# A change to a kernel

A Trainium2 kernel in raw Bass. Each change is traced through the code before it is run; then its result is given, and at the end why.

## The inputs

From the reference program:

~~~python
D_MODEL = 1024
BATCH = 1
SEQ = 512
DEPTH = 1
CHUNK = 64
QBLK = 128
A_QBLK = CHUNK
HEAD_DIM = 64
A_HEADS = 8
A_DIM = A_HEADS * HEAD_DIM
IDX_HEADS = 8
IDX_DIM = 64
TOPK_MAX = 256
B_HEADS = 8
B_DIM = B_HEADS * HEAD_DIM
C_HEADS = 4
C_HEAD_DIM = 128
C_DIM = C_HEADS * C_HEAD_DIM
N_MEM = 256
N_BRANCH = 3
D_FF = ((8 * D_MODEL // 3 + 255) // 256) * 256
REL_BUCKETS = 32
REL_MAX_DIST = 128
EPS = 1e-6
SPLIT_SIZES = (A_DIM, A_DIM, A_DIM, IDX_HEADS * IDX_DIM, IDX_DIM, IDX_HEADS,
               B_DIM, B_DIM, B_DIM, C_DIM, N_BRANCH * D_MODEL)
N_IN = sum(SPLIT_SIZES)
DEPTH_2 = 2
N_A = DEPTH_2 // 2
N_B = DEPTH_2 - N_A
PLE_DIM = 256
ROPE_THETA = 10000.0
A_HEADS_2 = 4
A_DQK = 128
A_DV = 256
A_QK = A_HEADS_2 * A_DQK
A_VW = A_HEADS_2 * A_DV
A_CONV = 4
A_CHUNK = 64
A_COLS = 2 * A_QK + 3 * A_VW + 2 * A_HEADS_2
B_KV_HEADS = 4
B_HD = 128
DILATED_GROUPS = ((128, 1), (512, 4), (2048, 16))
B_GROUPS = len(DILATED_GROUPS)
B_QW = B_GROUPS * B_KV_HEADS * B_HD
def setup_inputs(seed=0):
    out = dict(first_inputs(seed))
    for name, value in second_inputs(seed + 1).items():
        if name != "x":
            out[name + "_2"] = value
    return out
def setup_inputs(seed=0):
    import zlib
    import numpy as np
    out = dict(_drawn_inputs(seed))
    spreads = {}
    factors = {'b_gate': 8.0,
     'g_mem': 8.0,
     'g_mix_post': 3.319,
     'g_ffn_pre': 3.147,
     'g_ffn_post': 4.719,
     'hnorm_a_2': 3.598,
     'norm_kv_2': 8.0,
     'knorm_2': 8.0,
     'norm_b_2': 8.0,
     'qnorm_b_2': 8.0,
     'ple_norm_2': 7.307}
    for name, (base, spread) in spreads.items():
        noise = np.random.default_rng([zlib.crc32(name.encode()), seed]).standard_normal(out[name].shape)
        drawn = base * np.exp(spread * noise) if base else spread * noise
        out[name] = __import__('jax').numpy.asarray(drawn.astype(out[name].dtype))
    for name, factor in factors.items():
        out[name] = (out[name] * factor).astype(out[name].dtype)
    return out
~~~

## The kernel

This version passes the check below. Parts that the changes do not touch are left out, as marked.

~~~python
from contextlib import ExitStack
import math
import numpy as np
import concourse.bass as bass
from concourse import mybir
F32 = mybir.dt.float32
F32R = mybir.dt.float32r
ALU = mybir.AluOpType
ACT = mybir.ActivationFunctionType
AX_X = mybir.AxisListType.X
ds = bass.ds
P = 128
S = 512
# ... lines 14 to 23 left out
BUCKETS = 32
SPAN = 640
# ... lines 26 to 74 left out
SQ = {n: i for i, n in enumerate(["ident", "ntri", "nones", "bmask", "mmask", "adm"])}
TILE_AT = [0, 512, 1024, 896]
TILE_N = [512, 384, 256, 128]
PACK = 1280
ROW_AT = [0, 128, 384, 768]
def constants():
    p, f = np.arange(P)[:, None], np.arange(P)[None, :]
    sq = np.zeros((P, len(SQ), P), np.float32)
    sq[:, SQ["ident"]] = p == f
    sq[:, SQ["ntri"]] = -1.0 * (p >= f)
    sq[:, SQ["nones"]] = -1.0
    sq[:, SQ["bmask"]] = p < f
    sq[:, SQ["mmask"]] = np.where(p <= f, 0.0, NEG)
    sq[:, SQ["adm"]] = np.where((p < 64) & (f >= 64), FILL, 0.0)
    rel = (np.arange(SPAN) - 511).astype(np.int32)
    n = np.abs(rel)
    ratio = np.log(np.maximum(n, 1).astype(np.float32) / np.float32(8)) / np.float32(math.log(16)) * np.float32(8)
    large = np.minimum(8 + ratio.astype(np.float32).astype(np.int32), 15)
    bucket = np.where(rel > 0, 16, 0) + np.where(n < 8, n, large)
    onehot = (np.arange(BUCKETS)[:, None] == bucket[None, ::-1]).astype(np.float32)
    inv = np.float32(10000.0) ** (-np.arange(0, 128, 2, dtype=np.float32) / np.float32(128))
    ang = np.arange(S, dtype=np.float32)[:, None] * inv[None, :]
    rope = np.stack([np.cos(ang), np.sin(ang)], 1).astype(np.float32)
    q, k = p, np.arange(4 * P)[None, :] - 3 * P
    dil = np.zeros((P, 256 + 512 + 512), np.float32)
    dist = q - k
# ... lines 101 to 111 stand in the diff
LAG_T, LAG_OUT = 3, 4
BESIDE_C = [("iq", 0, 0, 5), ("iq", 1, 5, 8), ("aqk", 0, 13, 7)]
BESIDE_A = [("bqk", s, 8 * s, 8) for s in range(4)]
SCORE_STEPS = [6, 7, 8, 9, 10, 11, 14, 15, 16, 17, 18, 19]
IK_W = 72
def in_step(beside, step):
    return [(stage, s, b, k) for stage, s, first, steps in beside for b in range(2) for k in range(KD)
            if first + (KD * b + k) * steps // (2 * KD) == step]
def slabs_begun(beside, step):
    return [p[:2] for p in in_step(beside, step - 1) if p[2:] == (0, 0)]
def slabs_finished(beside, step):
    return [p[:2] for p in in_step(beside, step - 1) if p[2:] == (1, KD - 1)]
def score_pairs(step):
    return [(j, j // 3, 1 + j % 3) for j, at_step in enumerate(SCORE_STEPS) if at_step == step]
def score_bank(j):
    return 2 if j < 6 else 0
def word_of(u):
    return 4 * (u % 4)
def at(base, i, o, unroll=2):
    return base + o + unroll * i, (base + o) % 2, (base + o) // 2 + unroll // 2 * i
def over_slabs(eng, stage, body, first=0, count=None, unroll=2):
    n = COUNT[stage] - first if count is None else count
    full = n // unroll if n > unroll else 0
    if full:
        with eng.Fori(0, full) as i:
            for s in range(unroll):
                body(i, first + s, first + s + unroll * i)
    for s in range(full * unroll, n):
        body(0, first + s, first + s)
def build(nc, A):
    ctx = ExitStack()
    with ctx:
        _program(nc, A, ctx)
def _program(nc, A, ctx):
    SB0 = 16512
    ARENA = 115
    def place(name, kib, words, dtype=F32, parts=P):
        return nc.alloc_sbuf_tensor_at(name, [parts, words], dtype, offset=SB0 + int(kib * 1024))
    def arena(name, kib, words, dtype=F32, parts=P):
        return place(name, ARENA + kib, words, dtype, parts)
    def sem(name):
        return ctx.enter_context(nc.semaphore(name))
    resid = place("resid", 0, NT * D)
    R3 = resid[:].rearrange("p (t d) -> p t d", t=NT)
    raw = place("raw", 16, 2 * SLAB)
    w_hi = place("w_hi", 32, 2 * SLAB, F32R)
    w_lo = place("w_lo", 48, 2 * SLAB, F32R)
    h_hi = place("h_hi", 64, KD * S, F32R)
    h_lo = place("h_lo", 80, KD * S, F32R)
# ... lines 161 to 167 stand in the diff
    def small(name, words):
        t = place(name, SMALL[0], words)
        SMALL[0] += -(-words * 4 // 32) * 32 / 1024
        assert SMALL[0] <= ARENA
        return t
    NN = len(NORMS)
    sumsq = small("sumsq", NN * NT * 4)
    meansq = small("meansq", NN * NT)
    rstd = small("rstd", NN * NT)
    half_neg = small("half_neg", 16)
    iw = small("iw", NT * 8)
    negmax = small("negmax", 16)
    total = small("total", 16)
    inverse = small("inverse", 16)
    gate_bias = small("gate_bias", 2)
    a_col = small("a_col", 16)
    em_col = small("em_col", 16)
    den = small("den", 16)
    den_inv = small("den_inv", 16)
    head_ss = small("head_ss", 16)
    head_ms = small("head_ms", 16)
    head_rs = small("head_rs", 16)
    top8 = small("top8", 24)
    def const(name):
        return sq[:, SQ[name] * P:(SQ[name] + 1) * P]
    ROW = NT * D
# ... lines 194 to 212 left out
    sums_r = place("sums_r", 103.5, 2 * P, F32R)
    aqkT = arena("aqkT", 32, 8 * S)
    ya_hi, ya_lo = arena("ya_hi", 32, 4 * S, F32R), arena("ya_lo", 40, 4 * S, F32R)
    av = arena("av", 58, NT * HALF)
    onehot = arena("onehot", 54, SPAN, parts=BUCKETS)
    rel_sb = arena("rel_sb", 57, 8, parts=BUCKETS)
    bias_row = arena("bias_row", 60, SPAN, parts=8)
    bias = arena("bias", 66, 8 * S)
    offset = [arena(f"offset{a}", 53 + 2 * a, S) for a in range(2)]
    prob = [arena(f"prob{a}", 82 + 2 * a, S) for a in range(4)]
    probT = [place(f"probT{a}", 99.5 + 2 * a, S) for a in range(2)]
    merged_hi, merged_lo = arena("merged_hi", 48, KD * S, F32R), arena("merged_lo", 64, KD * S, F32R)
    gate = [arena(f"gate{a}", 80 + 2 * a, S) for a in range(2)]
    term, summed = arena("term", 84, S), arena("summed", 86, S)
    rows_out = arena("rows_out", 0, ROW)
    f_hi, f_lo = arena("f_hi", 0, NF * S, F32R), arena("f_lo", 44, NF * S, F32R)
    ff_sig, ff_prod = arena("ff_sig", 88, S), arena("ff_prod", 90, S)
    y_hi, y_lo = [ya_hi, yb_hi, yc_hi], [ya_lo, yb_lo, yc_lo]
    qk2T = arena("qk2T", 0, KD * S)
    V1W = 257
    v1 = arena("v1", 16, NT * 4 * V1W)
    o2, z2 = arena("o2", 33, ROW), arena("z2", 49, ROW)
    conv = [arena(f"conv{a}", 65 + 2 * a, S) for a in range(2)]
    convsig = [arena(f"convsig{a}", 69 + 2 * a, S) for a in range(2)]
    decay = [arena("decay0", 65, PACK), place("decay1", 80, PACK)]
# ... lines 238 to 243 stand in the diff
    pT_hi, pT_lo = place("pT_hi", 68, 2 * S, F32R), place("pT_lo", 72, 2 * S, F32R)
    hk_hi, hk_lo = arena("hk_hi", 0, KD * S, F32R), arena("hk_lo", 16, KD * S, F32R)
    xs_b = arena("xs_b", 48, ROW)
    k3, v3 = arena("k3", 40, NT * HALF), arena("v3", 32, NT * HALF)
    k3T, z3T = arena("k3T", 24, 4 * S), arena("z3T", 40, 4 * S)
    q3 = [arena(f"q3{g}", 48 + 8 * g, NT * HALF) for g in range(3)]
    q3T = arena("q3T", 0, 12 * S)
    rope_gc, rope_gs = arena("rope_gc", 72, NT * P), arena("rope_gs", 74, NT * P)
    rope_u = [arena("rope_u0", 76, HALF), arena("rope_u1", 82, HALF)]
    rope_sq = arena("rope_sq", 84, NT * HALF)
    p_rows2 = arena("p_rows2", 78, NT * 256)
    pT2_hi, pT2_lo = arena("pT2_hi", 48, 2 * S, F32R), arena("pT2_lo", 52, 2 * S, F32R)
    prob3 = [arena(f"prob3{a}", 64 + 6 * a, 3 * S) for a in range(4)]
    prob3T = [place(f"prob3T{a}", 80 + 2 * a, S) for a in range(2)]
    prob_y = place("prob_y", 84, S)
    y3_hi, y3_lo = place("y3_hi", 64, 4 * S, F32R), place("y3_lo", 72, 4 * S, F32R)
# ... lines 260 to 269 stand in the diff
    raw_init = sem("raw_init")
    t_done, t_hi, t_lo = sem("transposed"), sem("transposed_hi"), sem("transposed_lo")
    n_sq, n_ms, n_rs, n_xs = sem("norm_sumsq"), sem("norm_meansq"), sem("norm_rstd"), sem("norm_scaled")
    r_tile, r_cols, tile_done = sem("resid_tile_updated"), sem("resid_cols_updated"), sem("whole_tile_done")
    chain_v, chain_a = sem("vector_chain"), sem("scalar_chain")
    col_made, bias_mm, bias_row_made = sem("col_made"), sem("bias_mm"), sem("bias_row_made")
    x_mm, x_relu, x_acc = sem("index_mm"), sem("index_relu"), sem("index_acc")
    at_log, at_neg, at_exp, at_norm = sem("logits"), sem("logits_negated"), sem("exponents"), sem("probs")
    at_tr, at_trc, at_out, at_hi, at_lo = (sem(n) for n in ("probs_T", "probs_T_copied", "attn_out", "attn_hi", "attn_lo"))
    selected = sem("selected")
    sums_made, st_sl = sem("sums_constants"), sem("stick_sp_lo")
    at_y = sem("attn_bank_read")
    mask_made, offset_made = sem("masks_made"), sem("offset_made")
    st_z, st_ln, st_sp, st_r, st_a, st_am, st_pv, st_hi, st_lo = (sem(n) for n in (
        "stick_z", "stick_ln", "stick_sp", "stick_r", "stick_a", "stick_masked", "stick_pv", "stick_hi", "stick_lo"))
    cv, cv_sig = sem("conv_done"), sem("conv_sig")
    merge_step, ffn_step = sem("merge_step"), sem("ffn_step")
    lo_merged, lo_ffn, cv_mul = sem("merged_lo_made"), sem("ffn_lo_made"), sem("conv_first_silu")
    iw_T, iw_made = sem("index_weights_T"), sem("index_weights")
    m_abs, m_rows, m_colT, m_cols = (sem(n) for n in ("gate_rows_ln", "gate_rows", "gate_cols_T", "gate_cols"))
    m_s, m_e, m_em, m_w, m_out, m_h, m_ss, m_ms, m_rs, m_y = (sem(n) for n in (
        "mlstm_s", "mlstm_decay", "mlstm_masked", "mlstm_w", "mlstm_out", "mlstm_h", "mlstm_ss", "mlstm_ms", "mlstm_rs", "mlstm_y"))
    v1_ones = sem("v1_ones")
    rp_pow = sem("rope_k_pow")
    rp_sq, rp_ms, rp_rs, rp_done, rp_T, rp_Tc = (sem(n) for n in (
        "rope_squares", "rope_ms", "rope_rs", "rope_done", "rope_T", "rope_T_copied"))
    w_sum = sem("window_sums")
    iq_lo = sem("first_index_query_lo")
    seam_lo, rows_made = sem("seam_slab_lo_piece"), sem("projected_rows_gained")
    first_lo = sem("first_slabs_lo")
    out_done = sem("out_done")
# ... lines 301 to 310 left out
    def diagonals(buf):
        return [buf[:, 0:1024].rearrange("p (t c) -> p t c", t=2)[:, :, 0:P],
                buf[:, TILE_AT[3]:TILE_AT[3] + 2 * P].rearrange("p (t c) -> p t c", t=2)]
# ... lines 314 to 319 left out
    def _(sp):
        for t in range(2):
            sp.dma_start(mem_rows[:, t * D:(t + 1) * D], A["mem"][t * P:(t + 1) * P, :]).then_inc(ld_mem[t], 16)
        sp.dma_start(sq[:], A["c_sq"]).then_inc(ld_const, 16)
# ... lines 324 to 409 left out
    def _(pool):
# ... lines 411 to 515 left out
        for h in range(4):
            pool.wait_ge(m_e, h + 1)
            keep_causal(decay[h % 2], m_em, False)
# ... lines 519 to 557 left out
    def _(pe):
        def mm(out, lhsT, rhs, start, stop, **kw):
            return pe.matmul(out, lhsT, rhs, start=start, stop=stop, **kw)
        def mm3(out, l_hi, l_lo, r_hi, r_lo, start, stop):
            mm(out, l_hi, r_hi, start, False)
            mm(out, l_hi, r_lo, False, False)
            return mm(out, l_lo, r_hi, False, stop)
# ... lines 565 to 617 left out
        def gemm_T(stage, x_hi, x_lo, kt=KD, tok=S, first=0, count=None, after=None, whole=True):
# ... lines 619 to 630 left out
        def gemm_wide(stage, c, x_hi, x_lo, half, kt=KD, ready=None, bank_free=None, between=None, after_tile=None):
# ... lines 632 to 654 left out
        def gemm_rows(stage, x_hi, x_lo, kt=KD, tok=S, width=256, first=0, count=None, after=None, between=None, whole=True):
# ... lines 656 to 676 left out
        mm(banks[0:8, 2, 0:512], rel_sb[:], onehot[:, 0:512], True, True)
        mm(banks[0:8, 3, 0:SPAN - 512], rel_sb[:], onehot[:, 512:SPAN], True, True).then_inc(bias_mm, 1)
# ... lines 679 to 725 left out
        for step in range(16 + LAG_OUT):
            if step < 16:
                h, t = divmod(step, 4)
                attn_logits(U_C + step, lambda u: mm(banks[:, 4 + u % 2, 0:N_MEM], cqT[:, h * S + t * P:h * S + (t + 1) * P],
# ... lines 730 to 733 left out
            if step >= LAG_OUT:
# ... lines 735 to 741 left out
                for m in range(2):
                    ins = mm(banks[:, 7, t * P:(t + 1) * P], mv[:, m * HALF + h * P:m * HALF + (h + 1) * P],
# ... lines 744 to 750 left out
            for j, pair, t in score_pairs(step):
# ... lines 752 to 755 left out
                for b in range(2):
                    rows = slice(64 * b, 64 * b + 64)
                    mm(banks[:, score_bank(j) + b, 0:(t + 1) * P], iqT[rows, pair * S + t * P:pair * S + (t + 1) * P],
# ... lines 759 to 767 left out
        def pair_logits(n):
            pe.wait_ge(at_neg, U_A + n)
            for m in (n, n + 1):
# ... lines 771 to 773 left out
                mm(banks[:, 4 + m % 2, 0:w], aqkT[rows, (h // 2) * S + t * P:(h // 2) * S + (t + 1) * P],
                   aqkT[rows, (4 + h // 2) * S:(4 + h // 2) * S + w], True, True).then_inc(at_log, 1)
        def pair_outputs(n):
# ... lines 777 to 780 left out
            for kt in range(t + 1):
                for b in range(2):
                    h = 2 * pair + b
                    ins = mm(banks[64 * b:64 * b + 64, 7, t * P:(t + 1) * P], av[:, kt * HALF + h * 64:kt * HALF + (h + 1) * 64],
# ... lines 785 to 805 left out
        def stick_tiles(h):
            return [flat[:, stick_at(h) + TILE_AT[kt]:stick_at(h) + TILE_AT[kt] + TILE_N[kt]] for kt in range(NT)]
        def stick_z_mm(h, tiles):
            rows = slice(64 * (h % 2), 64 * (h % 2) + 64)
            for kt in tiles:
                ins = mm(stick_tiles(h)[kt], bqkT[rows, (4 + h // 2) * S + kt * P:(4 + h // 2) * S + (kt + 1) * P],
                         bqkT[rows, (h // 2) * S + kt * P:(h // 2 + 1) * S], kt != 3, False, skip_group_check=True)
            ins.then_inc(st_z, 1)
        def stick_sums(h, part, pairs):
            for jt, kt in pairs:
                off = (kt - jt) * P
                ins = mm(stick_tiles(h)[jt][:, off:], sums_r[:, 0:P] if jt == kt else sums_r[:, P:2 * P],
                         part[:, TILE_AT[kt]:TILE_AT[kt] + TILE_N[kt]], False, part is sp_lo and kt == NT - 1, skip_group_check=True)
            return ins
        def stick_pair(p):
# ... lines 821 to 823 left out
            for kt in range(NT):
                for b in range(2):
                    h = 2 * p + b
                    ins = mm(banks[64 * b:64 * b + 64, p % 2, kt * P:], bv[:, kt * HALF + h * 64:kt * HALF + (h + 1) * 64],
                             stick_a[h % 4][:, TILE_AT[kt]:TILE_AT[kt] + TILE_N[kt]], kt == 0, kt == NT - 1, skip_group_check=True)
# ... lines 829 to 942 left out
        by_halves("ffn", [(2 * slots[s], 2, ffn_weights(slots[s]), pieces_in("ffn_in", s, 3 * s + 1, in_turn)) for s in range(2)])
        body_ffn(0, 2, 2, pieces_in("ffn_in", 2, 7, [(0, 0), (0, 4), (1, 0), (1, 4)]))
        over_slabs(pe, "ffn_in", body_ffn, 3, NF - 3)
        gemm_whole("ffn_out", f_hi, f_lo, lambda k: pe.wait_ge(lo_ffn, k + 1))
        def gate_row_weights(w, b, k):
            return slot_of(w, BASE["gt2"] % 2)[:, k * P:(k + 1) * P]
        def qk_weights(w, b, k):
            return slot_of(w, BASE["qk2"] % 2)[:, k * 256 + b * P:k * 256 + (b + 1) * P]
        by_halves("a2", [(2 * (BASE["gt2"] % 2), 1, gate_row_weights, pieces_in("gt2", 0, 10, [(0, 0), (0, 4)])),
                         (2 * (BASE["qk2"] % 2), 2, qk_weights, pieces_in("qk2", 0, 11, [(0, 0), (0, 2), (0, 4), (0, 6)]))])
        qk_pieces = pieces_in("qk2", 1, 14, [(0, 0), (0, 2), (0, 4), (0, 6)])
        gemm_T("qk2", h_hi, h_lo, first=1, count=3, after=lambda k: qk_pieces(0, k), whole=False)
        gemm_wide("v2", 0, h_hi, h_lo, 1)
        wait_emptied(EV_A["v2"], EV_V["v2"])
        gemm_wide("v2", 1, h_hi, h_lo, 0)
        for c in range(2):
            wait_emptied(EV_A["v2"] + 2 * (c + 1), EV_V["v2"] + 2 * (c + 1))
            gemm_wide("o2", c, h_hi, h_lo, 1 - c)
        for c in range(2):
            pe.wait_ge(ev_a, EV_A["o2"] + 4 * (c + 1))
            gemm_wide("z2", c, h_hi, h_lo, 1 - c)
        pe.wait_ge(m_rows, 2)
        pe.wait_ge(ev_v, EV_V["z2"] + 4)
        for n, row in enumerate((a_row, em_row)):
            for t in range(NT):
                ins = pe.transpose(banks[:, 6, 16 * n + 4 * t:16 * n + 4 * t + 4], row[:, t * P:(t + 1) * P], const("ident")[0:4, 0:4])
# ... lines 969 to 981 stand in the diff
                    ins = mm(flat[:, TILE_AT[kt]:TILE_AT[kt] + TILE_N[kt]], qk2T[:, (4 + h) * S + kt * P:(4 + h) * S + (kt + 1) * P],
                             qk2T[:, h * S + kt * P:(h + 1) * S], kt != 3, kt in (0, 2, 3), skip_group_check=True)
                ins.then_inc(m_s, 1)
            if step >= 1:
                h = step - 1
                if step == 1:
                    pe.wait_ge(m_cols, 2)
                if step == 4:
                    pe.wait_ge(m_w, 4)
                    transposes("y2", rows_of(o2), 2)
                for t in range(NT):
                    if h:
                        pe.wait_ge(m_h, 4 * (h - 1) + t + 1)
                    for kt in range(t + 1):
                        off = TILE_AT[kt] + (t - kt) * P
                        ins = mm(banks[:, 4 + t, 0:V1W], wts[h % 2][:, off:off + P], v1[:, (4 * kt + h) * V1W:(4 * kt + h + 1) * V1W], kt == 0, kt == t)
                    ins.then_inc(m_out, 1)
                    if (step, t) == (4, 2):
                        transposes("y2", rows_of(o2), 2, first=2)
        def rest_of_y2():
            pe.wait_ge(m_h, 16)
            pe.wait_ge(ld_p, 16)
            transposes("p0", lambda t: p_rows[:, t * 256:(t + 1) * 256], 2)
            transposes("y2b", rows_of(o2), 4, first=4)
        gemm_wide("wout2", 0, y2_hi, y2_lo, 0, ready=lambda k: pe.wait_ge(t_lo, TR["y2" if k < 4 else "y2b"] + k + 1), between=rest_of_y2)
# ... lines 1007 to 1073 left out
        def d_logits(u):
            h, t = divmod(u - U_D, 4)
            n = (t + 1) * P
            for w in range(3):
                k0 = max(0, n - 256) if w == 0 else 0
                c0 = 256 if (w, t) == (0, 3) else 0
                ins = mm(banks[:, 3 * (u % 2) + w, c0:c0 + n - k0], q3T[:, (4 * w + h) * S + t * P:(4 * w + h) * S + (t + 1) * P],
                         k3T[:, h * S + k0:h * S + n], True, True)
            return ins
        for step in range(16 + LAG_OUT):
# ... lines 1084 to 1090 left out
            if step >= LAG_OUT:
# ... lines 1092 to 1096 left out
                for kt in range(t + 1):
                    ins = mm(banks[:, 7, t * P:(t + 1) * P], v3[:, kt * HALF + h * P:kt * HALF + (h + 1) * P],
# ... lines 1099 to 1115 left out
    def _(act):
# ... lines 1117 to 1122 left out
        act.dma_start(onehot[:], A["c_onehot"]).then_inc(ld_onehot, 16)
        links = [0]
        def link(ins):
            links[0] += 1
            ins.then_inc(chain_a, 1)
            act.wait_ge(chain_a, links[0])
# ... lines 1129 to 1203 left out
        def exponents(u, buf, n):
            act.wait_ge(at_neg, u + 1)
            act.activation(buf[:, 0:n], buf[:, 0:n], ACT.Exp, bias=negmax[:, word_of(u):word_of(u) + 1], scale=-1.0,
# ... lines 1207 to 1210 left out
                act.wait_ge(at_out, u - 1)
            act.activation(dst[:, 0:n], banks[:, 6, 0:n], ACT.Copy).then_inc(at_trc, 1)
        U_C, U_A, U_D = 0, 16, 48
        for t in range(2):
            act.wait_ge(ld_mem[t], 16)
            squares("mem", t, mem_rows[:, t * D:(t + 1) * D])
        act.wait_ge(slab_in[0], 32)
        act.activation(slot_of(w_hi, 0), slot_of(raw, 0), ACT.Copy).then_inc(hi_made, 1)
        act.wait_ge(col_made, 2)
        transposed_hi("mem", KD, V_GAIN["mem"], memT_hi, N_MEM)
        split_hi(0, "mk", 0)
        act.wait_ge(bias_row_made, 1)
        act.dma_start(scratch.ap(), bias_row[:]).then_inc(bias_out, 16)
        for t in range(NT):
            act.wait_ge(ld_x[t // 2], 16)
            squares("x", t, R3[:, t])
        each_slab("mk", to_T(mkT, N_MEM), split_first=False)
        split_hi(0, "mv", 0)
        act.wait_ge(slab_used, BASE["mv"] + 1)
        to_rows(mv, HALF, 2)(0, 0, 0, BASE["mv"] % 2)
        transposed_hi("x", 4, V_GAIN["x"], h_hi)
        split_hi(0, "mv", 1)
        transposed_hi("x", KD, V_GAIN["x"], h_hi, first=4)
        act.wait_ge(slab_used, BASE["mv"] + 2)
        to_rows(mv, HALF, 2)(0, 1, 1, (BASE["mv"] + 1) % 2)
# ... lines 1236 to 1242 stand in the diff
        def beside(slabs, step, empty):
            for stage, s in slabs_finished(slabs, step):
                act.wait_ge(slab_used, BASE[stage] + s + 1)
                empty[stage, s](0, s, s, (BASE[stage] + s) % 2)
            for stage, s in slabs_begun(slabs, step):
                split_hi(0, stage, s)
        def index_keys(i, s, j, slot):
            act.activation(ikT[0:64, :], banks[0:64, 2 * slot, :], ACT.Copy)
            act.activation(ikT[64:128, :], banks[0:64, 2 * slot, :], ACT.Copy).then_inc(ev_a, 1)
        def index_relus(step):
            for j, pair, t in score_pairs(step):
                act.wait_ge(x_mm, 2 * j + 2)
                if j >= 2:
                    act.wait_ge(x_acc, 2 * j - 2)
                for b in range(2):
                    at_ = 2 * (j % 2) + b
                    act.activation(relu[:, at_ * S:at_ * S + (t + 1) * P], banks[:, score_bank(j) + b, 0:(t + 1) * P], ACT.Relu,
                                   scale=0.125).then_inc(x_relu, 1)
        each_slab("ik", index_keys)
        empty_c = {("iq", 0): to_T(iqT), ("iq", 1): to_T(iqT), ("aqk", 0): to_T(aqkT, scale=0.125)}
        for step in range(16 + LAG_OUT):
            index_relus(step - 1)
            if 0 <= step - LAG_T < 16:
                u = U_C + step - LAG_T
                copy_probs(u, probT[u % 2], N_MEM)
# ... lines 1268 to 1301 left out
        for step in range(8 + 2):
            if step < 8:
# ... lines 1304 to 1311 left out
                for n, c in enumerate((LATER, FIRST)):
                    act.wait_ge(chain_a, made[n])
                    made[n] = chained(act.activation(e[:, c], e[:, c], ACT.Exp, scale=-1.0))
# ... lines 1315 to 1317 left out
            if 1 <= step <= 8:
                h = step - 1
                for n, c in enumerate((LATER, FIRST)):
                    act.wait_ge(st_r, 2 * h + n + 1)
                    act.activation(stick_a[h % 4][:, c], flat[:, stick_at(h) + c.start:stick_at(h) + c.stop], ACT.Exp).then_inc(st_a, 1)
# ... lines 1323 to 1333 left out
        act.dma_start(dil[:], A["c_dil"]).then_inc(ld_late, 16)
# ... lines 1335 to 1379 left out
        act.dma_start(gain_row[:], A["g_ffn_post"].partition_broadcast(P)).then_inc(ld_gain, 16)
# ... lines 1381 to 1390 left out
        each_slab("ffn_out", None, 0, COUNT["ffn_out"] - 1)
        projection_squares("ffn_out", "fpost", "a2", "a2", lambda: split_hi(0, "ffn_out", COUNT["ffn_out"] - 1), lambda: split_hi(0, "gt2", 0))
        act.wait_ge(ev_v, EV_V["gt2"])
        act.dma_start(gain_row[:, 0:P], A["knorm_2"].partition_broadcast(P)).then_inc(ld_gain, 16)
        act.dma_start(gain_row[:, P:2 * P], A["qnorm_b_2"].partition_broadcast(P)).then_inc(ld_gain, 16)
        def conv_sigmoid(i, s, j, slot):
            act.wait_ge(cv, 2 * j + 1)
            act.activation(convsig[0][:], conv[0][:], ACT.Sigmoid).then_inc(cv_sig, 1)
            act.wait_ge(cv, 2 * j + 2)
            act.activation(convsig[1][:], conv[1][:], ACT.Sigmoid).then_inc(ev_a, 1)
        act.wait_ge(slab_used, BASE["qk2"])
        split_hi(0, "qk2", 0)
        act.wait_ge(m_rows, 1)
        link(act.activation(nf_row[:], f_row[:], ACT.Abs))
        link(act.activation(nf_row[:], nf_row[:], ACT.Exp, scale=-1.0))
        act.activation(nf_row[:], nf_row[:], ACT.Ln, bias=1.0).then_inc(m_abs, 1)
        for s in range(COUNT["qk2"]):
            if s + 1 < COUNT["qk2"]:
                split_hi(0, "qk2", s + 1)
            else:
                split_hi(0, "v2", 0)
            conv_sigmoid(0, s, s, (BASE["qk2"] + s) % 2)
        rows_v = v1[:].rearrange("p (t h c) -> p t h c", t=NT, h=4)
        for c in range(2):
            split_group("v2", c, c > 0)
            for t in (0, 2):
# ... lines 1417 to 1425 stand in the diff
        act.wait_ge(slab_used, BASE["wout2"])
        load_p(0)
        act.wait_ge(m_cols, 1)
        act.activation(em_col[:], em_col[:], ACT.Exp).then_inc(m_cols, 1)
# ... lines 1430 to 1440 stand in the diff
                    split_hi(0, "wout2", 0)
            if step >= 2:
                h = step - 2
                if h:
                    act.wait_ge(m_ss, h)
                for t in range(NT):
                    act.wait_ge(m_h, 4 * h + t + 1)
                    ins = act.activation(junk[:, 256 * t:256 * t + 256], o2[:, t * D + h * 256:t * D + (h + 1) * 256], ACT.Square,
                                         accum_out=head_ss[:, 4 * h + t:4 * h + t + 1])
                    if (step, t) == (5, 2):
                        transposed_hi("y2", 4, V_HEAD, y2_hi, first=2)
                ins.then_inc(m_ss, 1)
            if step == 4:
                transposed_hi("y2", 2, V_HEAD, y2_hi)
        act.wait_ge(m_ss, 4)
        transposed_hi("p0", 2, None, pT_hi)
        transposed_hi("y2b", KD, V_HEAD, y2_hi, first=4)
        def gated_addition(out_stage, g_name, gate_stage, plain_stage, cols_before, next_norm):
            for c in range(2):
                split_group(out_stage, c, False)
                for t in range(NT):
                    act.wait_ge(ev_v, EV_V[out_stage] + 4 * c + t + 1)
                    square_columns(g_name, c, t)
            split_hi(0, plain_stage, 0)
            for t in range(NT):
                wait_tile(act, plain_stage, t)
# ... lines 1467 to 1543 left out
        for step in range(16 + LAG_OUT):
# ... lines 1545 to 1547 left out
            if step < 16:
# ... lines 1549 to 1555 left out
                act.activation(packed, packed, ACT.Exp, bias=negmax[:, least:least + 1], scale=-1.0,
# ... lines 1557 to 1559 left out
    def _(dve):
        links = [0]
        def link(ins):
            links[0] += 1
            ins.then_inc(chain_v, 1)
            dve.wait_ge(chain_v, links[0])
# ... lines 1566 to 1589 left out
        def mean_squares(norm, tiles=NT, first=0):
# ... lines 1591 to 1595 left out
            link(dve.tensor_reduce(meansq[:, c], pieces, AX_X, ALU.add))
# ... lines 1597 to 1619 left out
        def normalise(u, buf, n):
            dve.wait_ge(at_exp, u + 1)
            b = word_of(u)
            link(dve.reciprocal(inverse[:, b:b + 1], total[:, b:b + 1]))
# ... lines 1624 to 1693 left out
        link(ins)
# ... lines 1695 to 1739 left out
        dve.tensor_copy(sums_r[:], sq[:, SQ["ntri"] * P:(SQ["ntri"] + 2) * P]).then_inc(sums_made, 1)
        for step in range(8 + 2):
            for n, c in enumerate((LATER, FIRST)) if step < 8 else ():
# ... lines 1743 to 1746 left out
                link(dve.scalar_tensor_tensor(out=sp_raw[:, c], in0=flat[:, at_z + c.start:at_z + c.stop], scalar=0.0,
                                              in1=stick_a[step % 4][:, c], op0=ALU.max, op1=ALU.add))
                if n == 0:
                    d = sp_raw[:, TILE_AT[1]:TILE_AT[1] + P]
                    dve.tensor_tensor(d, d, const("bmask"), ALU.mult)
                    d = sp_raw[:, TILE_AT[3]:TILE_AT[3] + 2 * P].rearrange("p (t c) -> p t c", t=2)
                    link(dve.tensor_tensor(d, d, const("bmask").unsqueeze(1).broadcast_to([P, 2, P]), ALU.mult))
                else:
                    d = sp_raw[:, 0:P]
                    link(dve.tensor_tensor(d, d, const("bmask"), ALU.mult))
# ... lines 1757 to 1855 left out
        dve.tensor_scalar(f_row[:], f_row[:], gate_bias[0:4, 1:2], None, ALU.add).then_inc(m_rows, 1)
        for s in range(COUNT["qk2"]):
            slot = (BASE["qk2"] + s) % 2
            dve.wait_ge(slab_used, BASE["qk2"] + s + 1)
            for b in range(2):
                f, bank, acc = 2 * s + b, banks[:, 2 * slot + b, :], conv[b]
                tap = lambda j: col[:, V_CONV + KD * j + f:V_CONV + KD * j + f + 1]
                link(dve.tensor_scalar(acc[:], bank, tap(3), None, ALU.mult))
                for d in (1, 2, 3):
                    ins = dve.scalar_tensor_tensor(out=acc[:, d:], in0=bank[:, 0:S - d], scalar=tap(3 - d), in1=acc[:, d:],
                                                   op0=ALU.mult, op1=ALU.add)
                    if d < 3:
                        link(ins)
# ... lines 1869 to 1874 left out
                    dve.wait_ge(ev_a, EV_A["qk2"] + s + 1)
                dve.scalar_tensor_tensor(out=qk2T[:, f * S:(f + 1) * S], in0=conv[b][:], scalar=1.0 if f < 4 else 128.0 ** -0.5,
                                         in1=convsig[b][:], op0=ALU.mult, op1=ALU.mult).then_inc(ev_v if b else cv_mul, 1)
            dve.wait_ge(cv_mul, s + 1)
            dve.wait_ge(ev_v, EV_V["qk2"] + s + 1)
        dve.wait_ge(m_abs, 1)
        link(dve.tensor_scalar(f_row[:], f_row[:], -1.0, 0.0, ALU.mult, ALU.max))
        link(dve.tensor_tensor(nf_row[:], f_row[:], nf_row[:], ALU.add))
        link(dve.tensor_tensor_scan(f_row[:], nf_row[:], nf_row[:], 0.0, ALU.add, ALU.max))
        link(dve.tensor_tensor(a_row[:], i_row[:], f_row[:], ALU.add))
        link(dve.tensor_tensor_scan(m_row[:], a_row[:], a_row[:], 0.0, ALU.max, ALU.max))
        dve.tensor_tensor(em_row[:], f_row[:], m_row[:], ALU.subtract).then_inc(m_rows, 1)
        rows_v = v1[:].rearrange("p (t h c) -> p t h c", t=NT, h=4)
        for c in range(2):
            for t in (1, 3):
                wait_tile(dve, "v2", t, c)
                dve.tensor_copy(rows_v[:, t, 2 * c:2 * c + 2, 0:256], banks[:, 4 * (1 - c) + t, :].rearrange("p (h c) -> p h c", h=2)).then_inc(ev_v, 1)
        for c in range(2):
            for t in range(NT):
                dve.wait_ge(ev_a, EV_A["z2"] + 4 * c + t + 1)
                part = z2[:, t * D + 512 * c:t * D + 512 * c + 512]
                dve.tensor_tensor(part, banks[:, 4 * (1 - c) + t, :], part, ALU.mult).then_inc(ev_v, 1)
        dve.wait_ge(m_colT, 1)
        dve.tensor_copy(em_col[:], banks[:, 6, 16:32])
        dve.tensor_copy(a_col[:], banks[:, 6, 0:16]).then_inc(m_cols, 1)
        for step in range(4 + 2):
# ... lines 1901 to 1907 stand in the diff
            if step >= 2:
                h = step - 2
                dve.wait_ge(m_ss, h + 1)
                c = slice(4 * h, 4 * h + 4)
                dve.tensor_scalar(head_ms[:, c], head_ss[:, c], 1.0 / 256, EPS, ALU.mult, ALU.add).then_inc(m_ms, 1)
            if step == 4:
# ... lines 1914 to 1926 stand in the diff
                        transposed_lo("y2", 4, V_HEAD, y2_hi, y2_lo, first=2)
            if step >= 2:
                h = step - 2
                dve.wait_ge(m_rs, h + 1)
                for t in range(NT):
                    c = slice(t * D + h * 256, t * D + (h + 1) * 256)
                    ins = dve.scalar_tensor_tensor(out=o2[:, c], in0=o2[:, c], scalar=head_rs[:, 4 * h + t:4 * h + t + 1], in1=z2[:, c],
                                                   op0=ALU.mult, op1=ALU.mult)
                ins.then_inc(m_y, 1)
        transposed_lo("p0", 2, None, pT_hi, pT_lo)
        transposed_lo("y2b", KD, V_HEAD, y2_hi, y2_lo, first=4)
        def gated_addition(out_stage, g_name, gate_stage, plain_stage):
            for c in range(2):
                for t in range(NT):
                    part = R3[:, t, 512 * c:512 * c + 512]
                    wait_tile(dve, out_stage, t, c)
                    dve.tensor_tensor(part, banks[:, 4 * c + t, :], part, ALU.add).then_inc(ev_v, 1)
            dve.wait_ge(ev_v, EV_V[plain_stage])
            scaled_rows(g_name, mean_squares(g_name), resid, xs)
            for t in range(NT):
                wait_tile(dve, plain_stage, t)
                dve.tensor_copy(ple_proj[:, t * D + 512:(t + 1) * D], banks[:, 2 * t + 1, :]).then_inc(ev_v, 1)
            transposed_lo(g_name, KD, V_GAIN[g_name], h_hi, h_lo)
            dve.wait_ge(ev_v, EV_V[plain_stage] + 4)
            gates, proj = (b[:].rearrange("p (t d) -> p t d", t=NT) for b in (ple_gate, ple_proj))
            for j in range(2 * NT):
# ... lines 1953 to 1956 left out
                link(dve.tensor_tensor(gates[:, t, c], gates[:, t, c], proj[:, t, c], ALU.mult))
# ... lines 1958 to 1963 left out
        def rope_tables(gain):
            cos_sin = rope[:].rearrange("p (t s c) -> p t s c", t=NT, s=2)
            gains = gain_row[:, gain:gain + P].rearrange("p (s c) -> p s c", s=2)
            gc, gs = (b[:].rearrange("p (t s c) -> p t s c", t=NT, s=2) for b in (rope_gc, rope_gs))
            for half in range(2):
                cos, sin = cos_sin[:, :, 0, :], cos_sin[:, :, 1, :]
                own, other = (gains[:, s, :].unsqueeze(1).broadcast_to([P, NT, 64]) for s in (half, 1 - half))
                dve.tensor_tensor(gc[:, :, half, :], cos, own, ALU.mult)
                ins = dve.scalar_tensor_tensor(out=gs[:, :, half, :], in0=sin, scalar=1.0 if half else -1.0, in1=other,
                                               op0=ALU.mult, op1=ALU.mult)
            link(ins)
        def rope_rows(group):
            dst = k3 if group == 0 else q3[group - 1]
            half = 0 if group == 0 else (group + 1) % 2
            for t in range(NT):
                bank, turned = banks[:, 4 * half + t, :], rope_u[t % 2]
                x = bank.rearrange("p (h c) -> p h c", h=4)
                u = turned[:].rearrange("p (h c) -> p h c", h=4)
                gc = rope_gc[:, t * P:(t + 1) * P].unsqueeze(1).broadcast_to([P, 4, P])
                gs = [rope_gs[:, t * P + 64 * k:t * P + 64 * k + 64].unsqueeze(1).broadcast_to([P, 4, 64]) for k in range(2)]
                dve.wait_ge(rp_sq, 4 * group + t + 1)
                dve.tensor_tensor(u[:, :, 0:64], x[:, :, 64:128], gs[0], ALU.mult)
                link(dve.tensor_tensor(u[:, :, 64:128], x[:, :, 0:64], gs[1], ALU.mult))
                link(dve.tensor_tensor(x, x, gc, ALU.mult))
                dve.tensor_tensor(dst[:, t * HALF:(t + 1) * HALF], bank, turned[:], ALU.add).then_inc(ev_v, 1)
                ins = dve.tensor_reduce(head_ss[:, 4 * t:4 * t + 4], rope_sq[:, t * HALF:(t + 1) * HALF].rearrange("p (h c) -> p h c", h=4),
                                        AX_X, ALU.add)
# ... lines 1991 to 1997 stand in the diff
        rope_tables(P)
        transposed_lo("b3", KD, V_GAIN["b3"], h_hi, h_lo)
        for t in (1, 3):
            wait_tile(dve, "kv3", t, 1)
            dve.tensor_scalar(v3[:, t * HALF:(t + 1) * HALF], banks[:, 4 + t, :], root_of("kv3", t), None, ALU.mult).then_inc(ev_v, 1)
        rope_rows(1)
        rope_rows(2)
        transposed_lo("p1", 2, None, pT2_hi, pT2_lo)
        rope_rows(3)
        for s in range(COUNT["z3"]):
            dve.wait_ge(ev_a, EV_A["z3"] + s + 1)
            part = z3T[:, 2 * s * S:2 * (s + 1) * S]
            dve.tensor_tensor(part, flat[:, 2048 + 1024 * s:3072 + 1024 * s], part, ALU.mult).then_inc(ev_v, 1)
        dve.wait_ge(rp_Tc, 16)
        for step in range(16 + LAG_OUT):
            if step < 16:
                u, t = U_D + step, step % 4
                n = (t + 1) * P
                n0 = min(n, 256)
                b = word_of(u)
                dve.wait_ge(at_log, u + 1)
                dve.wait_ge(at_tr, u - 3)
                buf, b0 = prob3[u % 4], 3 * (u % 2)
                if t == 3:
                    parts = [(buf[:, 256:256 + 1280], flat[:, b0 * 512 + 256:b0 * 512 + 1536], dil[:])]
                elif t == 2:
                    parts = [(buf[:, S - 256:S], banks[:, b0, 0:256], dil[:, 0:256]),
                             (buf[:, S:S + 2 * n].rearrange("p (w c) -> p w c", w=2), banks[:, b0 + 1:b0 + 3, 0:n],
                              dil[:, 256:].rearrange("p (w c) -> p w c", w=2)[:, :, S - n:S])]
                else:
                    parts = [(buf[:, S - n:S + 2 * n].rearrange("p (w c) -> p w c", w=3), banks[:, b0:b0 + 3, 0:n],
                              dil[:].rearrange("p (w c) -> p w c", w=5)[:, 0:5:2, 256 - n:256])]
                for i, (packed, logits, mask) in enumerate(parts):
# ... lines 2031 to 2033 left out
                    if i < len(parts) - 1:
                        link(ins)
                ins.then_inc(at_neg, 1)
            if 2 <= step <= 17:
# ... lines 2038 to 2041 left out
                link(dve.reciprocal(inverse[:, b:b + 1], total[:, b:b + 1]))
                dve.wait_ge(w_sum, 2 * (step - 1))
                dve.tensor_scalar(buf[:, S:S + n], buf[:, S:S + n], inverse[:, b:b + 1], None, ALU.mult).then_inc(at_norm, 1)
            if (step - LAG_OUT) % 4 == 3 and step >= LAG_OUT:
# ... lines 2046 to 2050 left out
                link(dve.tensor_copy(hi, y))
# ... lines 2052 to 2061 left out
def kernel(**inputs):
# ... lines 2063 to 2069 left out
    for name in _INS:
        a = _np.asarray(inputs[name])
        a = a.reshape(a.shape[1:]) if name in _FLAT else a
        if name == "p_2":
            a = a.reshape(a.shape[0], a.shape[2], a.shape[3])
        laid_out[name] = _np.ascontiguousarray(a)
    laid_out.update(constants())
    for name, a in laid_out.items():
        arrays[f"in_{name}"] = a
        aps[name] = nc.dram_tensor(f"in_{name}", a.shape, _mybir.dt.from_np(a.dtype), kind="ExternalInput").ap()
    out = nc.dram_tensor("out", (1, S, D), _mybir.dt.float32, kind="ExternalOutput").ap()
# ... lines 2081 to 2084 left out
~~~

## The check

Each version is built for the chip and then run in the instruction-level simulator with its race detector on. The run must end, and the outputs must be finite and agree with the reference within bounds. A version can fail by a data race, a semaphore race, a deadlock, NaN or inf, wrong values, a read of memory that it has not written, or a refusal by the build. The simulator fills memory that was never written with NaN and refuses most reads of bytes that still belong to an earlier tile.

## Change 1, to the kernel above

~~~diff
--- before.py
+++ after.py
@@ -101,11 +101,7 @@
     dil[:, 0:256] = np.where((dist >= 0) & (dist <= 128), 0.0, NEG)[:, 256:]
     for i, r in ((0, 4), (1, 16)):
         dil[:, 256 + 512 * i:768 + 512 * i] = np.where((dist >= 0) & (dist % r == 0), 0.0, NEG)
-    pick = np.zeros((4, 4, P), np.float32)
-    for h in range(4):
-        pick[h, h] = 1.0
-    return {"c_sq": sq.reshape(P, -1), "c_onehot": onehot, "c_rope": rope, "c_dil": dil,
-            "c_pick": pick.reshape(4, -1)}
+    return {"c_sq": sq.reshape(P, -1), "c_onehot": onehot, "c_rope": rope, "c_dil": dil}
 def head_and_tile(n):
     return 2 * (n // 8) + n % 2, n % 8 // 2
 N_VEC = 12
@@ -161,7 +157,6 @@
     sq = place("sq", 96, len(SQ) * P)
     dil = place("dil", 99.5, 1280)
     rope = place("rope", 104.5, NT * 128)
-    pick = place("pick", 106.5, 4 * P)
     gain_row = place("gain_row", 108.5, D)
     col = place("col", 112.5, V_ROWS)
     SMALL = [113.0]
@@ -238,6 +233,7 @@
     wts = [arena("wts0", 70, PACK), place("wts1", 85, PACK)]
     rows4 = [arena(n, 75 + 2 * i, S, parts=4) for i, n in enumerate(["i_row", "f_row", "nf_row", "a_row", "m_row", "em_row"])]
     i_row, f_row, nf_row, a_row, m_row, em_row = rows4
+    m_all = [arena(f"m_all{h}", 75 + 2 * h, S) for h in range(3)] + [place("m_all3", 106.5, S)]
     y2_hi, y2_lo = arena("y2_hi", 0, KD * S, F32R), arena("y2_lo", 65, KD * S, F32R)
     ple_proj, ple_gate = arena("ple_proj", 33, ROW), arena("ple_gate", 49, ROW)
     p_rows = place("p_rows", 64, NT * 256)
@@ -260,10 +256,12 @@
     banks = ctx.enter_context(nc.psum_tensor("banks", [P, 8, 512], F32))
     flat = banks[:].rearrange("p b n -> p (b n)")
     scratch = nc.dram_tensor("bias_scratch", (8, SPAN), F32, kind="Internal")
+    row_scratch = nc.dram_tensor("row_scratch", (4, S), F32, kind="Internal")
     ld_vec, ld_const = sem("ld_vec"), sem("ld_const")
     ld_x, ld_mem = [sem("ld_x0"), sem("ld_x1")], [sem("ld_mem0"), sem("ld_mem1")]
     ld_onehot, bias_out, ld_bias, ld_gain, ld_p = (sem(n) for n in ("ld_onehot", "bias_out", "ld_bias", "ld_gain", "ld_p"))
     ld_gates, ld_late = sem("ld_gates"), sem("ld_late")
+    row_out, row_in = sem("stabiliser_row_out"), sem("stabiliser_rows_in")
     slab_in = [sem("slab_in0"), sem("slab_in1")]
     hi_made, lo_made, slab_used = sem("hi_made"), sem("lo_made"), sem("slab_used")
     ev_a, ev_v = sem("emptied_by_scalar"), sem("emptied_by_vector")
@@ -969,13 +967,9 @@
         ins.then_inc(m_colT, 1)
         pe.wait_ge(ev_a, EV_A["wout2"])
         pe.wait_ge(ev_v, EV_V["wout2"])
-        pe.wait_ge(ld_late, 48)
         for step in range(4 + 1):
             if step < 4:
                 h = step
-                if h:
-                    pe.wait_ge(m_e, h)
-                mm(banks[:, 3, :], pick[0:4, h * P:(h + 1) * P], m_row[:], True, True).then_inc(m_s, 1)
                 if h:
                     pe.wait_ge(m_w, h)
                 for kt in range(NT):
@@ -1236,7 +1230,6 @@
         split_hi(0, "cq", 0)
         each_slab("cq", to_T(cqT), split_first=False)
         act.dma_start(rope[:].rearrange("p (t c) -> p t c", t=NT), A["c_rope"].rearrange("(t p) b c -> p t (b c)", p=P)).then_inc(ld_late, 16)
-        act.dma_start(pick[0:4, :], A["c_pick"]).then_inc(ld_late, 16)
         act.dma_start(gain_row[:], A["g_mix_post"].partition_broadcast(P)).then_inc(ld_gain, 16)
         for b in range(2):
             act.dma_start(gate_bias[0:4, b:b + 1], A["b_gate_a_2"][4 * b:4 * b + 4].rearrange("(h o) -> h o", o=1)).then_inc(ld_gates, 16)
@@ -1417,9 +1410,14 @@
                 wait_tile(act, "v2", t, c)
                 act.activation(rows_v[:, t, 2 * c:2 * c + 2, 0:256], banks[:, 4 * (1 - c) + t, :].rearrange("p (h c) -> p h c", h=2),
                                ACT.Copy).then_inc(ev_a, 1)
+        act.wait_ge(m_rows, 2)
+        act.dma_start(row_scratch.ap(), m_row[:]).then_inc(row_out, 16)
         for c in range(2):
             split_group("o2", c)
             sigmoid_group("o2", c, 1 - c, o2)
+        act.wait_ge(row_out, 16)
+        for h in range(4):
+            act.dma_start(m_all[h][:], row_scratch.ap()[h].partition_broadcast(P)).then_inc(row_in, 16)
         for c in range(2):
             split_group("z2", c)
             sigmoid_group("z2", c, 1 - c, z2)
@@ -1430,11 +1428,12 @@
         for step in range(4 + 2):
             if step < 4:
                 h = step
-                act.wait_ge(m_s, 2 * h + 1)
+                if h == 0:
+                    act.wait_ge(row_in, 64)
                 if h >= 2:
                     act.wait_ge(m_w, h - 1)
                 for kt in range(NT):
-                    ins = act.activation(decay[h % 2][:, TILE_AT[kt]:TILE_AT[kt] + TILE_N[kt]], banks[:, 3, kt * P:], ACT.Exp,
+                    ins = act.activation(decay[h % 2][:, TILE_AT[kt]:TILE_AT[kt] + TILE_N[kt]], m_all[h][:, kt * P:], ACT.Exp,
                                          bias=a_col[:, 4 * kt + h:4 * kt + h + 1], scale=-1.0)
                 ins.then_inc(m_e, 1)
                 if step == 0:
@@ -1901,7 +1900,7 @@
             if step < 4:
                 h = step
                 dve.wait_ge(m_em, h + 1)
-                dve.wait_ge(m_s, 2 * h + 2)
+                dve.wait_ge(m_s, h + 1)
                 if h >= 2:
                     dve.wait_ge(m_out, 4 * (h - 1))
                 dve.tensor_tensor(wts[h % 2][:], flat[:, 0:PACK], decay[h % 2][:], ALU.mult).then_inc(m_w, 1)
@@ -1914,13 +1913,15 @@
                 transposed_lo("y2", 2, V_HEAD, y2_hi, y2_lo)
             if 1 <= step <= 4:
                 h = step - 1
+                dve.wait_ge(m_out, 4 * h + 4)
+                sums = banks[:, 4:8, 256:257]
+                den_h, em_h, inv_h = (x[:].rearrange("p (t h) -> p t h", h=4)[:, :, h:h + 1] for x in (den, em_col, den_inv))
+                link(dve.scalar_tensor_tensor(out=den_h, in0=sums, scalar=-1.0, in1=em_h, op0=ALU.mult, op1=ALU.max))
+                link(dve.tensor_tensor(den_h, sums, den_h, ALU.max))
+                link(dve.reciprocal(inv_h, den_h))
                 for t in range(NT):
                     i4 = slice(4 * t + h, 4 * t + h + 1)
                     y = o2[:, t * D + h * 256:t * D + (h + 1) * 256]
-                    dve.wait_ge(m_out, 4 * h + t + 1)
-                    link(dve.tensor_scalar(den[:, i4], banks[:, 4 + t, 256:257], -1.0, em_col[:, i4], ALU.mult, ALU.max))
-                    link(dve.tensor_tensor(den[:, i4], banks[:, 4 + t, 256:257], den[:, i4], ALU.max))
-                    link(dve.reciprocal(den_inv[:, i4], den[:, i4]))
                     dve.scalar_tensor_tensor(out=y, in0=banks[:, 4 + t, 0:256], scalar=den_inv[:, i4], in1=y, op0=ALU.mult,
                                              op1=ALU.mult).then_inc(m_h, 1)
                     if (step, t) == (4, 2):
@@ -1991,7 +1992,7 @@
             link(ins)
             dve.tensor_scalar(head_ms[:, 0:16], head_ss[:, 0:16], 1.0 / P, EPS, ALU.mult, ALU.add).then_inc(rp_ms, 1)
         dve.wait_ge(ld_gain, 64)
-        dve.wait_ge(ld_late, 48)
+        dve.wait_ge(ld_late, 32)
         rope_tables(0)
         rope_rows(0)
         dve.wait_ge(ev_v, EV_V["kv3"] + 4)
~~~

### Trace

1. The diff, hunk by hunk.
 - `constants()` drops `c_pick`; `pick` (106.5 KiB) goes.
 - `m_all` adds three tiles at arena 75, 77, 79 and one at 106.5, each [128, 512] F32.
 - DRAM `row_scratch` (4, 512) and semaphores `row_out`, `row_in` are added.
 - PE loses the `ld_late` wait, the `m_e` wait and the bank 3 broadcast matmul, so `m_s` rises once per head.
 - ACT loses the `pick` load. It stores `m_row` before the o2 groups and loads four broadcast rows between o2 and z2.
 - ACT's decay exponent reads `m_all[h]` after `row_in` 64 instead of bank 3 after `m_s`.
 - DVE waits `m_s` at h+1.
 - DVE's denominators become one batch over four banks behind `m_out` 4h+4.
 - DVE's `ld_late` wait goes from 48 to 32.

2. Space for `m_all`. Each tile is 512 × 4 = 2048 bytes. `m_all0..2` cover arena 75–81, the old `i_row`, `f_row` and `nf_row`. `m_all3` covers 106.5–108.5, exactly where `pick` lay, between `rope` (104.5 + 2) and `gain_row`. `wts0` covers 70–75 and ends where `m_all0` begins. `a_row` at 81 and `m_row` at 83 are untouched, so the store's source is not a destination of the loads.

3. Can the loads overwrite rows still in use? DVE reads `i_row` for `a_row`, `nf_row` for the first scan, and `f_row` last in `dve.tensor_tensor(em_row[:], f_row[:], m_row[:], ALU.subtract).then_inc(m_rows, 1)`. The earlier ones are each followed by a `link`. ACT's `act.wait_ge(m_rows, 2)` comes after all of them. PE transposes only `a_row` and `em_row`, outside 75–81. The old `f_lo` bytes on partitions 4–127 were read by ffn_out matmuls, which ACT passed in that stage's `projection_squares`. Ordered.

4. The DRAM round trip. `m_row` is written by a linked scan, so its bytes are complete before `m_rows` reaches 2. The store adds 16 to `row_out`, and ACT waits 16 before issuing the loads. The Trainium skill's DMA page says that a DMA reading what another wrote needs the first one's full completion count, since a shared queue gives no order; that wait is here. Four loads add 64 to `row_in`, and the reader waits for the whole 64, so partial counts of four concurrent DMAs cannot satisfy it early. `ap()[h].partition_broadcast(P)` gives 128 × 512, matching the tile. `m_rows` has only two increments in sequence, so neither wait is ambiguous.

5. Could the new `m_rows` 2 wait stop ACT? DVE needs the qk2 loop and `m_abs`; ACT supplies both before v2. DVE reaches `m_rows` 2 before its v2 copies. No cycle.

6. Decay on ACT. For kt = 0, 1, 2, 3 the slices `m_all[h][:, kt*P:]` have 512, 384, 256, 128 columns, equal to `TILE_N`. The values are row h of `m_row` on every partition, as the pick matmul gave. Does losing the `m_s` wait expose the destination? `decay0` (arena 65–70) lies over conv and convsig; DVE's last reads there precede `m_rows` 2. `decay1` (80–85) lies over `h_lo`, read by PE for z2. ACT holds `act.wait_ge(m_cols, 1)`, which follows `m_colT`, posted by a PE transpose after the z2 matmuls; the Trainium skill's TensorE page has matmuls complete in program order. `a_col` is covered by that wait too. For h = 2, 3 the `m_w` h−1 wait guards reuse.

7. PE and `m_s`. The step 0 waits on `EV_A["wout2"]` and `EV_V["wout2"]` stay before the first write. Head 0 gives `m_s` 1, head 1 gives 2, head 3 gives 4; DVE asks 1, 2, 4. Packed scores use words 0–1279, banks 0–2. Head h is written after `m_w` h, the completion of DVE's read of head h−1. The removed `m_e` wait protected only bank 3, whose broadcast matmul is gone. ACT has no remaining `m_s` wait in these lines.

8. The batched denominators. `banks[:, 4:8, 256:257]` is [128, 4, 1], and `den_h`, `em_h`, `inv_h` take words h, 4+h, 8+h, 12+h, also [128, 4, 1]. That agrees with `i4` = 4t+h in the y operation. Each instruction has at most one PSUM input, which the Trainium skill's PSUM page allows. All three are linked, so the scalars are complete before y reads them. `em_col`'s exponent reaches DVE through `m_cols` 2, PE, then `m_out`.

9. Does reading all four banks collide with PE? Head h's last increment is `m_out` 4h+4. PE's next write to bank 4+t waits `m_h` 4h+t+1, posted after the linked batch. Head 0: DVE waits 4; PE's bank 4 waits `m_h` 1. Middle head 2: 12 and then 9. No overlap.

10. Does waiting for all four t close a cycle? For ordinary heads, PE's t = 3 needs `m_h` 4h, from the previous head. At step 4, PE runs `transposes("y2", rows_of(o2), 2, first=2)` between t = 2 and t = 3, so `m_out` 16 now lies behind those transposes and DVE needs it before any y of head 3. Their source, columns k = 2, 3, is head 1, whose `m_y` is posted in DVE step 3. The evacuation of k = 0, 1 needs `transposed_hi` on ACT in step 4 (after `m_h` 12) and `transposed_lo` on DVE ahead of the new wait; both are available. Only a wait inside the second pair for k = 2's own evacuation would close a cycle: ACT does that after `m_h` 15 and DVE after y at t = 2. The body of `transposes` is left out. Two at a time fits a pair of banks reused every two, but the printed lines do not settle it.

11. Later reuse of 75–81. `y2_lo` chunks k = 5, 6, 7 fall there. DVE writes them in `y2b`, long after ACT's reads, through `m_e`, `m_em` and DVE's own wait. The place of `junk` is left out.

12. `ld_late` now gets rope 16 and dil 16, so 32 is the full total and rope and dil are both landed. PE read neither, so its dropped wait guarded only `pick`.

13. Weighing. No printed line gives a certain fault. The riskiest new access is the `m_all` read by ACT after the scratch round trip, closed by `act.wait_ge(row_in, 64)` behind `act.wait_ge(row_out, 16)`. The remaining risk is a hang at step 4 through the unprinted bank waits of `transposes`. A pass is forecast.

Verdict before the run: it passes the check (chance of passing: 79 in 100).

### Result

The version passed the check. It also gave the right result on a Trainium2 chip.

## Why change 1 passed

A near version failed with a data race:

~~~text
RaceCondition: Single-core race (core 0)
READ(m_all3_155) without proper synchronization with prior op WRITE(junk_77) which is Activation instruction #514, but this READ is only synchronized with Activation instructions through #509.
Prior Instruction I-9308 : ACT Activation wait:S[mlstm_h]>=1 out=[dt.float32@junk_77_set:[[1024, 128], [1, 256]], dt.float32@head_ss_73_set:[[16, 128], [1, 1]]] in=[dt.float32@o2_136_set:[[4096, 128], [1, 256]], 0, 1, 0] func=ActivationFunctionType.Square 
[cut]
~~~

From that version to this one:

~~~diff
--- before.py
+++ after.py
@@ -234,5 +234,5 @@
     rows4 = [arena(n, 75 + 2 * i, S, parts=4) for i, n in enumerate(["i_row", "f_row", "nf_row", "a_row", "m_row", "em_row"])]
     i_row, f_row, nf_row, a_row, m_row, em_row = rows4
-    m_all = [arena(f"m_all{h}", (75, 77, 79, 87)[h], S) for h in range(4)]
+    m_all = [arena(f"m_all{h}", 75 + 2 * h, S) for h in range(3)] + [place("m_all3", 106.5, S)]
     y2_hi, y2_lo = arena("y2_hi", 0, KD * S, F32R), arena("y2_lo", 65, KD * S, F32R)
     ple_proj, ple_gate = arena("ple_proj", 33, ROW), arena("ple_gate", 49, ROW)
~~~

The place most easily broken is where the fourth broadcast row lives. `m_all[3]` is loaded before the z2 groups and read only at step 3, `m_all[h][:, kt*P:]` with h = 3, so its bytes must stay untouched through ACT's step 2. There ACT already squares head 0 into `junk`, after `m_h` reaches 1.

`place("m_all3", 106.5, S)` keeps it right: 2048 bytes at 106.5–108.5 KiB, after `rope` (104.5 + 2) and before `gain_row` at 108.5, the bytes that `pick` gave up.

The near version put it at arena 87–89. The message pairs the `junk` write of 256 words, waiting for `mlstm_h` 1, with a READ of `m_all3`, known to be synchronized only through Activation #509 while the write is #514. A 1 KiB write meeting 87–89 starts between arena 86 and 89, and a 1024-word `junk` ends by 93, so neither 75–81 nor 106.5 is touched.

The rule comes from the message: a read needs synchronization with an earlier write to its bytes, even on one engine. Here the write would also destroy the row's data.

The trace in hindsight. The forecast was right. Step 2 decided it, by laying `m_all3` between `rope` and `gain_row` in the bytes of `pick`. Step 13 ranked the scratch round trip as the riskiest access; the near run shows that placement broke more easily. Step 11 left the place of `junk` open; the message bounds it to arena 86–93, clear of both `m_all` regions. Step 10 rested on the left-out body of `transposes`; the pass settles that no hang occurs at step 4 with `m_out` 16 behind the second pair of transposes. The chip result was right too.

To carry over. When a matmul broadcast is replaced by rows held in SBUF, check each row's bytes against every scratch tile written between its load and its last read, including scratch written by the reading engine itself.
